# A change to a kernel

A Trainium2 kernel in raw Bass. Each change is traced through the code before it is run; then its result is given, and at the end why.

## The inputs

From the reference program:

~~~python
D_MODEL = 1024
BATCH = 1
SEQ = 512
DEPTH = 2
DEC_BATCH = 8
DEC_SEQ = 4
PAST_LEN = 1024
PAGE_SIZE = 128
N_MIXERS = 2
N_NSA = (DEPTH + 1) // 2
N_ML = DEPTH // 2
NSA_HEADS = 16
NSA_KV_HEADS = 4
NSA_HPG = NSA_HEADS // NSA_KV_HEADS
HEAD_DIM = D_MODEL // NSA_HEADS
CMP_LEN = 32
CMP_STRIDE = 16
CMP_HID = HEAD_DIM
SEL_BLK = 64
SEL_TOPK = 16
WINDOW = 512
Q_BLK = 128
FORCE_BONUS = 1e4
NSA_Q_W = NSA_HEADS * HEAD_DIM
NSA_KV_W = NSA_KV_HEADS * HEAD_DIM
NSA_IN = NSA_Q_W + 6 * NSA_KV_W + 3 * NSA_HEADS
ML_HEADS = 8
ML_DQK = D_MODEL // (2 * ML_HEADS)
ML_DV = D_MODEL // ML_HEADS
ML_CHUNK = 64
ML_QK_W = ML_HEADS * ML_DQK
ML_V_W = ML_HEADS * ML_DV
ML_IN = 2 * ML_QK_W + 2 * ML_V_W + 2 * ML_HEADS
D_FF = 4 * D_MODEL
CONV_W = 3
RMS_EPS = 1e-6
MASK_NEG = -1e30
kernel_name = "nsa_mlstm_hybrid_decode_step"
~~~

The reference program's inputs, by name, type and shape:

~~~text
x_prompt: float32 [1, 512, 1024]
x_sample: float32 [8, 4, 1024]
cache_nsa_kv: float32 [1, 80, 128, 4, 4, 64]
cache_nsa_win: float32 [1, 8, 512, 2, 4, 64]
state_mlstm_C: float32 [1, 8, 8, 128, 64]
state_mlstm_n: float32 [1, 8, 8, 64]
state_mlstm_m: float32 [1, 8, 8]
state_ffn_conv: float32 [2, 8, 2, 8192]
page_table: int32 [8, 8]
norm_g: float32 [2, 4, 1024]
w_nsa_in: float32 [1, 1024, 2608]
w_nsa_out: float32 [1, 1024, 1024]
w_cmp1: float32 [1, 2, 32, 64, 64]
w_cmp2: float32 [1, 2, 64, 64]
cmp_pos: float32 [1, 32, 2, 64]
w_ml_in: float32 [1, 1024, 3088]
b_ml_gate: float32 [1, 2, 8]
ml_head_norm: float32 [1, 1024]
w_ml_out: float32 [1, 1024, 1024]
w_ffn_up: float32 [2, 1024, 8192]
ffn_conv_w: float32 [2, 3, 8192]
ffn_conv_b: float32 [2, 8192]
w_ffn_down: float32 [2, 4096, 1024]
~~~

## The kernel

This version passes the check below. Parts that the changes do not touch are left out, as marked.

~~~python
from contextlib import ExitStack
import concourse.bass as bass
import numpy as np
from concourse import mybir
F32 = mybir.dt.float32
I32 = mybir.dt.int32
ALU = mybir.AluOpType
ACT = mybir.ActivationFunctionType
AX = mybir.AxisListType.X
P = 128
D = 1024
KT = D // P
SEQ = 512
NB, NS = 8, 4
SMP = NB * NS
T = SEQ + SMP
HALF = T // 2
# ... lines 18 to 21 left out
FLOOR = -1e26
PAST = 1024
PAGES, PAGE = 8, 128
HEADS, GROUPS, HPG, HD = 16, 4, 4, 64
ROWS = NS * HEADS
# ... lines 27 to 29 left out
MLH, DQK, DV = 8, 64, 128
TILES = [(i * P, P) for i in range(SEQ // P)] + [(SEQ, SMP)]
KVW = 1536
RING = 4
# ... lines 34 to 79 left out
class Chain:
    def __init__(self, eng, sem, base=0):
        self.eng, self.sem, self.base, self.k = eng, sem, base, 0
    def link(self, ins):
        self.k += 1
        ins.then_inc(self.sem, 1)
        self.eng.wait_ge(self.sem, self.base + self.k)
# ... lines 87 to 99 left out
NRM_ORDER = [(1, 0), (2, 0), (1, 1), (2, 1), (3, 0), (4, 0), (3, 1), (4, 1), (5, 0), (6, 0), (5, 1), (6, 1), (7, 0)]
SUM_ORDER = [(1, 0), (2, 0), (1, 1), (2, 1), (3, 0), (3, 1), (4, 0), (4, 1), (5, 0), (6, 0), (5, 1), (6, 1), (7, 0)]
GTH_ORDER = [(1, 0), (1, 1), (3, 0), (5, 0), (5, 1), (7, 0)]
# ... lines 103 to 112 stand in the diff
W_UP = [W_AO + 4, W_MO + 4]
FU = 32
FD = 16
# ... lines 116 to 138 left out
def trunk(nc, A, O, at, n_const):
    ctx = ExitStack()
    with ctx:
        def sb(name, width, dt=F32, rows=P):
            return ctx.enter_context(nc.sbuf_tensor(name, [rows, width], dt))
        def sem(name):
            return ctx.enter_context(nc.semaphore(name))
        PS = ctx.enter_context(nc.psum_tensor("PS", [P, 8, 512], F32))
        XT = sb("XT", KT * T)[:, :].rearrange("p (k t) -> p k t", k=KT)
        HTF = sb("HT", KT * T)
        HT = HTF[:, :].rearrange("p (k t) -> p k t", k=KT)
        OT = HT
        CONST = sb("CONST", n_const)
        ring = sb("ring", RING * SLOT)
        R = ring[:, :].rearrange("p (s k c) -> p s k c", s=RING, k=KT)
        NG = sb("NG", 64)
        CW = sb("CW", 384)
        CB = sb("CB", 128)
        HN = sb("HN", 8)
        POS = sb("POS", 32)
        WG = sb("WG", KT * 48)[:, :].rearrange("p (k c) -> p k c", k=KT)
        ones = sb("ones", P)
        eps = sb("eps", 1)
        turn = sb("turn", 4)
        RT = sb("RT", T)
        RR = sb("RR", T)
# ... lines 165 to 167 left out
        def const(name, dims=None, **kw):
# ... lines 169 to 171 left out
        ident = CONST[:, at["ident"][0]:at["ident"][0] + P]
# ... lines 173 to 183 left out
        SQ = arena[:, 0:KT * T].rearrange("p (k t) -> p k t", k=KT)
# ... lines 185 to 187 left out
        QT = a(KT * T, "p (n t) -> p n t", n=KT)
# ... lines 189 to 194 left out
        BP = a(8)
# ... lines 196 to 205 left out
        BC = a(496, "p (s g i j) -> p s g i j", s=2, g=2, i=4)
        SB = a(4 * 512, "p (s c) -> p s c", s=4)
        PTS = a(4 * 512, "p (s c) -> p s c", s=4)
        ST = a(4 * 6, "p (s f g) -> p s f g", s=4, f=3)
        b_ = area(ct_at)
# ... lines 211 to 216 stand in the diff
        f = area(0)
        YT = f(32 * T, "p (k t) -> p k t", k=32)
# ... lines 219 to 248 left out
        YR = arena[:, 13000:13000 + 5 * D].rearrange("p (i c) -> p i c", i=5)
        NP2 = NB // 2
        SELV = [ring[:, b * 2048:(b + 1) * 2048].rearrange("p (g c) -> p g c", g=PAGES) for b in range(2)]
        SELK = [ring[:, (2 + b) * 2048:(3 + b) * 2048].rearrange("p (g c) -> p g c", g=PAGES) for b in range(2)]
# ... lines 253 to 267 left out
        SST, SE = s_(12), s_(60)
# ... lines 269 to 282 left out
        TK = m_(120, "p (i q h) -> p i q h", i=5, q=3)
# ... lines 284 to 286 left out
        MP, DC, GB, DCT = m_(12, rows=MLH), m_(12, rows=MLH), m_(2, rows=MLH), m_(8, rows=MLH)
# ... lines 288 to 290 left out
        def in_ring(n, rows=P):
# ... lines 292 to 298 left out
        N0 = in_ring(512, NB).rearrange("p (h d) -> p h d", h=MLH)
        EXS = in_ring(256, SMP).rearrange("p (h t) -> p h t", h=MLH)
# ... lines 301 to 307 stand in the diff
        s_sqz, s_sqx = sem("s_sqz"), sem("s_sqx")
        s_dc, s_gth = sem("s_dc"), sem("s_gth")
        s_mm = sem("s_mm")
        s_qe, s_kve, s_ge, s_tk, s_tke = sem("s_qe"), sem("s_kve"), sem("s_ge"), sem("s_tk"), sem("s_tke")
        s_kvo, s_gso, s_gsi = sem("s_kvo"), sem("s_gso"), sem("s_gsi")
        s_z = sem("s_z")
        s_sil, s_sip, s_sie = sem("s_sil"), sem("s_sip"), sem("s_sie")
        s_pad, s_cvd, s_gel, s_y, s_ul = (sem(n) for n in ("s_pad", "s_cvd", "s_gel", "s_y", "s_ul"))
        s_pr, s_ev, s_ac, s_su, s_xs, s_c1, s_cva = (
            sem(n) for n in ("s_pr", "s_ev", "s_ac", "s_su", "s_xs", "s_c1", "s_cva"))
        s_ys, s_dp, s_da, s_de = (sem(n) for n in ("s_ys", "s_dp", "s_da", "s_de"))
        s_dw = [sem(f"s_down{i}") for i in range(3)]
        s_ubw = sem("s_ubw")
        s_mst, s_gte, s_qke, s_ve, s_oe, s_lg, s_row = (
            sem(n) for n in ("s_mst", "s_gte", "s_qke", "s_ve", "s_oe", "s_lg", "s_row"))
        s_rowe, s_tkm, s_tkv, s_ktm, s_kwv, s_rd = (
            sem(n) for n in ("s_rowe", "s_tkm", "s_tkv", "s_ktm", "s_kwv", "s_rd"))
        s_c0, s_c0t, s_c0e, s_n0t, s_qx = (sem(n) for n in ("s_c0", "s_c0t", "s_c0e", "s_n0t", "s_qx"))
        s_ma, s_md1, s_mex, s_md2, s_min, s_mi1, s_mit, s_md3, s_md4 = (
            sem(n) for n in ("s_ma", "s_md1", "s_mex", "s_md2", "s_min", "s_mi1", "s_mit", "s_md3", "s_md4"))
        s_ms, s_mrt, s_hv, s_mt, s_mo = (sem(n) for n in ("s_ms", "s_mrt", "s_hv", "s_mt", "s_mo"))
        s_kb, s_cu, s_cn, s_nu, s_nn, s_cst2 = (sem(n) for n in ("s_kb", "s_cu", "s_cn", "s_nu", "s_nn", "s_cst2"))
        s_cp, s_cpe, s_mlo, s_cso = (sem(n) for n in ("s_cp", "s_cpe", "s_mlo", "s_cso"))
        s_kvp, s_cjz, s_cjp = sem("s_kvp"), sem("s_cjz"), sem("s_cjp")
        s_cjl, s_slk, s_slv, s_wbk, s_wbv = ([sem(f"{n}{b}") for b in range(2)]
# ... lines 333 to 347 stand in the diff
        def fill_names(n):
            first = [("a", n, 0, a_) for a_ in range(8)]
            rest = []
            for a_ in range(8):
                rest += [("a", n, 1, a_), ("k", n, a_ // 4, a_ % 4)]
            return first, rest + [("k", n, b, q) for b in range(2) for q in (4, 5)]
        def turn_names():
            first, rest = fill_names(0)
            names = first + rest
            for p in range(NP2):
                first, rest = fill_names(p + 1) if p + 1 < NP2 else ([], [])
# ... lines 359 to 375 left out
        def turned(a_, bank):
            for g2 in range(2):
                for l2 in range(2):
                    dst = CT[64 * l2:64 * l2 + 64, a_ % 3].rearrange("p g c j -> p g (c j)")[:, g2:4:2, :]
                    src = PS[64 * g2:64 * g2 + 64, bank, l2:512:2]
                    yield g2, dst, src.rearrange("p (g x) -> p g x", g=2)
        def turned_pair(t, bank):
            for g2 in range(2):
                for l2 in range(2):
                    dst = CT[64 * l2:64 * l2 + 64, t % 3].rearrange("p g c j -> p g (c j)")[:, g2:4:2, :]
                    src = PS[64 * g2:64 * g2 + 64, bank, :].rearrange("p (g j l s) -> p l g j s", g=2, l=2, s=8)
                    yield g2, dst.rearrange("p g (j s) -> p g j s", s=8), src[:, l2]
        def head_rows(p, gp, g2, bank):
            rows = slice(64 * g2, 64 * g2 + 64)
            src = PS[rows, bank, gp * P:(gp + 1) * P].rearrange("p (x g h) -> p g h x", g=4, h=HPG)
# ... lines 391 to 741 left out
        def nsa_act(act):
# ... lines 743 to 815 left out
            def second_batch(n, heads_of):
# ... lines 817 to 827 left out
                for c in range(2):
                    last = nc.scalar.activation(GL[:, c, :, 0:NCMP], T2[:, c, :, 0:NCMP], ACT.Gelu_apprx_tanh,
                                                bias=BP[:, c:c + 1])
# ... lines 831 to 860 left out
        def nsa_dve(dve, chain):
# ... lines 862 to 891 left out
            chain.link(v.tensor_copy(BP[HD:P, 4:6], PS[0:HD, 4, 0:4:2]))
            v.tensor_tensor(BP[0:HD, 0:2], PS[0:HD, 4, 0:4:2], BP[0:HD, 4:6], ALU.add)
            v.tensor_tensor(BP[HD:P, 0:2], PS[HD:P, 4, 1:4:2], BP[HD:P, 4:6], ALU.add).then_inc(s_bpe, 1)
            compress(True, 0, 0)
            blocks(0)
# ... lines 897 to 903 stand in the diff
                    v.tensor_scalar(B2[:, n % 2, g2, :], const("negd"), sl, None, ALU.mult)
                    last = v.tensor_scalar(BC[:, n % 2, g2].rearrange("p i j -> p (i j)"), const("negc"), sl, None,
                                           ALU.mult)
                last.then_inc(s_stg, 1)
            def biased(p):
                n, i, br = PAIRS[p]
                w = unit_width(br, i)
                if p % 12 == 0:
                    dve.wait_ge(s_stg, n + 1)
                for g2 in range(2):
# ... lines 914 to 918 left out
                    bias = BC[:, n % 2, g2, i, :] if br == 0 else B2[:, n % 2, g2, (3 - i) * P:512]
                    v.tensor_tensor_reduce(out=SB[:, u % 4, 0:w], in0=PS[:, 2 * (p % 2) + g2, 0:w], in1=bias,
                                           scale=-1.0, scalar=-FLOOR, op0=ALU.add, op1=ALU.min,
                                           accum_out=ST[:, p % 4, 0, g2:g2 + 1]).then_inc(s_tt, 1)
# ... lines 923 to 935 left out
            def heads_out(n):
                dve.wait_ge(s_pv, 12 * (n + 1))
                v.tensor_copy(OT[:, n, 0:SEQ], PS[:, 6 + n % 2, :]).then_inc(s_ot, 1)
# ... lines 939 to 946 left out
                if p % 12 == 4 and p > 12 and p < NP:
                    heads_out(p // 12 - 1)
# ... lines 949 to 955 stand in the diff
                    return
                dve.wait_ge(s_jp, k + 1)
# ... lines 958 to 960 left out
                for g2, dst, src in turned_pair(t, k % 2):
                    if g2 == 1:
                        last = v.tensor_copy(dst, src)
# ... lines 964 to 969 left out
            def queries(p):
                if p >= 1:
                    dve.wait_ge(s_sqk, 3 * p)
                for gp in range(2):
                    for g2 in range(2):
# ... lines 975 to 977 left out
                        src = QT[rows, 4 * gp:4 * gp + 4, SEQ + 8 * p:SEQ + 8 * p + 8]
# ... lines 979 to 1106 left out
        def ml_loads(sp, slot):
# ... lines 1108 to 1113 left out
            sp.wait_ge(s_mm, M_MOG + 8)
            for h in range(MLH):
                sp.dma_start(C0[:, h], A["state_mlstm_C"][0, :, h].rearrange("b v d -> v b d")).then_inc(s_c0, 16)
            for q in range(4):
                sp.dma_start(NR[8 * q:8 * q + 8, :].rearrange("h (b d) -> h b d", b=2),
                             A["state_mlstm_n"][0, 2 * q:2 * q + 2].rearrange("b h d -> h b d")).then_inc(s_c0, 16)
            sp.dma_start(N0.rearrange("b h d -> b (h d)"), A["state_mlstm_n"][0].rearrange("b h d -> b (h d)"))\
                .then_inc(s_c0, 16)
            sp.wait_ge(s_cso, 16 * (MLH + 1))
            sp.wait_ge(s_mt, 1)
# ... lines 1124 to 1130 stand in the diff
                    pe.wait_ge(s_nrm, normed(4, h) + k + 1)
                    last = mm(PS[0:40, h, 0:HALF], WG[:, k, 0:40], HT[:, k, half(h)], start=(k == 0), stop=(k == KT - 1))
                last.then_inc(s_mm, 1)
# ... lines 1134 to 1146 left out
            def chunk(bank, r, mc):
                for k in range(KT):
                    for hf in range(2):
                        last = mm(PS[:, bank + hf, 0:HALF], R[:, r, k, mc * P:(mc + 1) * P],
                                  HT[:, k, hf * HALF:(hf + 1) * HALF], start=(k == 0), stop=(k == KT - 1))
                return last
            pe.wait_ge(s_gte, 4)
            for m in range(10):
# ... lines 1155 to 1161 left out
                t0, rows = TILES[i]
                r0 = k0 % RING
# ... lines 1164 to 1380 left out
        def ml_dve(dve, chain):
# ... lines 1382 to 1522 left out
            for u in range(16):
# ... lines 1524 to 1530 left out
                for h2 in range(2):
                    rows = slice(64 * h2, 64 * h2 + 64)
                    ps = PS[rows, 2 + u % 2, 260:260 + W129]
# ... lines 1534 to 1551 left out
        def ml_pool(pool):
            g = nc.gpsimd
            pool.wait_ge(s_row, 1)
            for w in range(17):
                if w >= 2:
                    pool.wait_ge(s_ma, w - 1)
                if w == 0:
                    n, t0, hs = SMP, SEQ, slice(0, 8)
                else:
                    c, hp = divmod(w - 1, 4)
                    n, t0, hs = P, c * P, slice(2 * hp, 2 * hp + 2)
# ... lines 1563 to 1602 left out
        def half(h):
            return slice(h * HALF, (h + 1) * HALF)
# ... lines 1605 to 1607 left out
        w_up = [A["w_ffn_up"][i].rearrange("(k p) c -> p k c", p=P) for i in range(DEPTH)]
        w_dn = [A["w_ffn_down"][i].rearrange("(g k p) c -> g p k c", p=P, k=KT) for i in range(DEPTH)]
        w_ml = A["w_ml_in"][0].rearrange("(k p) c -> p k c", p=P)
        w_mo = A["w_ml_out"][0].rearrange("(k p) c -> p k c", p=P)
        def halves(ap, n=T):
            return ap.rearrange("p (h c) -> p h c", h=2)
        @block.sync
        def _(sp):
            def slot(k, src):
                r = k % RING
# ... lines 1618 to 1635 stand in the diff
                    c0, w0 = (n % 2) * P + g2 * HD, ((2 * gp + g2) * HPG + h) * HD
                    sp.dma_start(R[:, n // 2, :, c0:c0 + HD], w_in[:, :, w0:w0 + HD]).then_inc(s_w[n // 2], 16)
# ... lines 1638 to 1644 stand in the diff
                        sp.dma_start(W1[64 * l2:64 * l2 + 64, c, :, r * HD:(r + 1) * HD],
                                     A["w_cmp1"][0, c].rearrange("(r l a) d h -> r l d a h", r=2, l=2)[r, l2])\
                            .then_inc(s_w1, 16)
                for b in range(2):
                    sp.dma_start(W2[64 * b:64 * b + 64, c, :], A["w_cmp2"][0, c]).then_inc(s_w1, 16)
# ... lines 1650 to 1666 left out
            def ffn_loads(l):
# ... lines 1668 to 1682 left out
                for d in range(FD):
# ... lines 1684 to 1687 left out
                    sp.dma_start(R[:, DN_RING[d % 3]], w_dn[l][d % 4, :, :, (d // 4) * 256:(d // 4 + 1) * 256])\
# ... lines 1689 to 1694 left out
        @block.tensor
        def _(pe):
            mm, tr = nc.tensor.matmul, nc.tensor.transpose
# ... lines 1698 to 1735 stand in the diff
                pe.wait_ge(s_gth, GTH_ORDER.index((idx, h)) + 1)
                sum_one(bank, h, 0, True, False)
                pe.wait_ge(s_sqz, SQZ0[idx] + 8 * h + 8)
                sum_one(bank, h, 7, False, True).then_inc(s_ss, 1)
            def z_sums(idx, banks):
                pe.wait_ge(s_gth, GTH_ORDER.index((idx, 0)) + 1)
                pe.wait_ge(s_sqz, SQZ0[idx] + 7)
                for h in range(2):
                    for k in (0, 6, 7):
                        last = sum_one(banks[h], h, k, k == 0, k == 7)
                    if h or idx == 3:
                        last.then_inc(s_ss, 1)
            def x_sum(idx, h, bank, ks):
                for k in ks:
                    pe.wait_ge(s_sqx, SQX0[idx] + 8 * h + k + 1)
# ... lines 1751 to 1760 stand in the diff
                return last
            def project():
                for n in range(8):
# ... lines 1764 to 1773 stand in the diff
                    for s in range(2):
                        arrived(W_KV + 2 * pr + s)
                    r0 = (W_KV + 2 * pr) % RING
                    for i, (t0, rows) in enumerate(TILES):
                        if m >= 8:
                            pe.wait_ge(s_kve, m - 7)
                        for k in range(KT):
                            last = mm(PS[0:rows, m % 8, :], HT[:, k, t0:t0 + rows], R[:, r0:r0 + 2, k, :],
# ... lines 1782 to 1788 stand in the diff
                        last = mm(PS[0:rows, m % 8, 0:48], HT[:, k, t0:t0 + rows], WG[:, k, 0:48],
                                  start=(k == 0), stop=(k == KT - 1))
                    last.then_inc(s_mm, 1)
# ... lines 1792 to 1829 left out
            def ffn(l):
# ... lines 1831 to 1846 left out
                for g in range(FU):
                    u = FU * l + g
                    bank = lambda j: (7 * g + j) % 8
# ... lines 1850 to 1912 left out
                for d, j in DN_ORDER:
# ... lines 1914 to 1928 left out
                    lhs = (a11, a12, s4, s3, a21, s2, a22)[j]
# ... lines 1930 to 1938 left out
            def state_rows(l):
                pe.wait_ge(s_ul, 64 * (l + 1))
                pe.wait_ge(s_da, 3 * (4 * l + 3) + 3)
                for t in range(9):
                    rows = ULS[:, 8 * t:8 * t + 8, :] if t < 8 else ULP
                    last = tr(PS[:, (4, 0, 1)[t // 4], (t % 4) * P:(t % 4 + 1) * P], rows.rearrange("p c r -> p (c r)"), ident)
                last.then_inc(s_sop, 1)
            def turn_back():
                pe.wait_ge(s_nrm, normed(7, 0) + 4)
                pe.wait_ge(s_soe, 6)
                for g in range(10):
                    i, hf = divmod(g, 2)
                    if g == 1:
# ... lines 1952 to 1963 stand in the diff
            ffn(0)
            state_rows(0)
# ... lines 1966 to 1971 left out
            z_sums(7, (5, 6))
            turn_back()
# ... lines 1974 to 1985 stand in the diff
                    nc.scalar.activation(SQ[:, k, half(h)], XT[:, k, half(h)], ACT.Square).then_inc(s_sqx, 1)
            def root(idx, h, bank):
                act.wait_ge(s_ss, summed(idx, h))
                nc.scalar.activation(RT[:, half(h)], PS[:, bank, 0:HALF], ACT.Sqrt, bias=eps[:, 0:1],
                                     scale=1.0 / D).then_inc(s_rt, 1)
            def out_chunk(m0, h, m):
                act.wait_ge(s_mm, m0 + 8 * h + m + 1)
                nc.scalar.activation(SQ[:, m, half(h)], PS[:, m % 4, 0:HALF], ACT.Square).then_inc(s_sqz, 1)
                copy(ZT[:, m, half(h)], PS[:, m % 4, 0:HALF]).then_inc(s_z, 1)
            def out_copies(idx, m0):
# ... lines 1996 to 2012 left out
                for g in range(2):
                    copy(UB[:, 32 * g:32 * (g + 1), :].rearrange("p c r -> p (c r)"), PS[:, 1 + g, :]).then_inc(s_sie, 1)
# ... lines 2015 to 2017 left out
            def last_squares(l):
                c = 4 * l + 3
                for k, h, n in ((6, 0, 1), (7, 1, 5), (6, 1, 6), (7, 0, 7)):
                    act.wait_ge(s_de, 7 * c + n)
                    nc.scalar.activation(SQ[:, k, half(h)], ZT[:, k, half(h)], ACT.Square).then_inc(s_sqz, 1)
            def project():
# ... lines 2024 to 2030 stand in the diff
                    act.wait_ge(s_mm, M_GATE + i + 1)
                    nc.scalar.activation(G[0:rows, i, :], PS[0:rows, (15 + i) % 8, 0:48], ACT.Sigmoid).then_inc(s_ge, 1)
            def ffn(l):
                cw = CW[:, :].rearrange("p (l j c) -> p l j c", l=2, j=3)
                cb = CB[:, :].rearrange("p (l c) -> p l c", l=2)
                def newest(g):
                    u = FU * l + g
                    for ag in range(2):
# ... lines 2039 to 2043 left out
                        nc.scalar.activation(CV[:, 2 * (g % 2) + ag, :], U[:, 2 * (g % 2) + ag, 2:562], ACT.Identity,
                                             bias=cb[:, l, n:n + 1], scale=cw[:, l, 2, n:n + 1]).then_inc(s_c1, 1)
# ... lines 2046 to 2060 left out
                for cp in range(4):
# ... lines 2062 to 2071 left out
                    for j, dst in ((0, P1T[0]), (3, Q7T[0]), (4, P1T[1])):
                        act.wait_ge(s_dp, 6 * c + j + 1)
                        copy(dst, PS[:, (7 * cp + j) % 8, 0:HALF]).then_inc(s_da, 1)
                last_squares(l)
            def state_rows(l):
                act.wait_ge(s_sop, l + 1)
                for g in range(3):
                    w = 512 if g < 2 else P
                    copy(SO[l][:, 512 * g:512 * g + w], PS[:, (4, 0, 1)[g], 0:w]).then_inc(s_soe, 1)
            def turn_back():
                for g in range(10):
# ... lines 2083 to 2092 stand in the diff
            ffn(0)
            for h in range(2):
                root(3, h, 5 + h)
# ... lines 2096 to 2101 left out
            act.wait_ge(s_ss, summed(7, 0))
            nc.scalar.activation(halves(RT[:, :]), PS[:, 5:7, 0:HALF], ACT.Sqrt, bias=eps[:, 0:1],
                                 scale=1.0 / D).then_inc(s_rt, 1)
            state_rows(1)
            turn_back()
        @block.vector
        def _(dve):
# ... lines 2109 to 2136 stand in the diff
                    ins = v.tensor_tensor(SQ[:, 0, half(h)], SQ[:, 0, half(h)], SQ[:, m, half(h)], ALU.add)
                    if m < 6:
                        chain.link(ins)
                    else:
                        ins.then_inc(s_gth, 1)
            def gather_pairs(idx):
                for c in (1, 2):
                    dve.wait_ge(s_sqz, SQZ0[idx] + c + 1)
                    chain.link(v.tensor_tensor(SQ[:, 0:2, :], SQ[:, 0:2, :], SQ[:, 2 * c:2 * c + 2, :], ALU.add))
                v.tensor_tensor(SQ[:, 0, :], SQ[:, 0, :], SQ[:, 1, :], ALU.add).then_inc(s_gth, 1)
# ... lines 2147 to 2161 left out
            def scaled(idx, h):
# ... lines 2163 to 2250 left out
            def ffn(l):
# ... lines 2252 to 2324 left out
                def pair_out(cp):
                    c = 4 * l + cp
                    p1, q7, q5 = P1T[0], Q7T[0], P1T[1]
                    ps = lambda j: PS[:, (7 * cp + j) % 8, 0:HALF]
# ... lines 2329 to 2340 left out
                    dve.wait_ge(s_mm, M_DN[l] + 4 * cp + 4)
                    tt(z2[:, 0:HALF], q7, ps(6), add).then_inc(s_de, 1)
                    dve.wait_ge(s_de, 7 * c + 7)
                    dve.sem_inc(s_z, 2)
                for d in range(3, FD + 1):
# ... lines 2346 to 2348 left out
                    if d == 15:
                        gather_pairs(3 + 4 * l)
# ... lines 2351 to 2357 stand in the diff
            before_ffn(0)
            ffn(0)
            before_ml()
            ml_dve(dve, chain)
# ... lines 2362 to 2365 left out
        @block.gpsimd
        def _(pool):
# ... lines 2368 to 2374 stand in the diff
            for c in range(2):
                pool.dma_start(kvo[:, :, c * 512:(c + 1) * 512], KVP[:, :, c * 512:(c + 1) * 512]).then_inc(s_kvp, 16)
# ... lines 2377 to 2381 left out
            wsi = A["cache_nsa_win"].rearrange("n b s c g d -> (n b) s (c g d)")
# ... lines 2383 to 2387 left out
            with nc.allow_non_contiguous_dma(reason="1536 gates change places"):
                for b in range(2):
                    for s in range(NS):
                        r0 = ROWS * b + HEADS * s
# ... lines 2392 to 2395 left out
            def ffn(l):
# ... lines 2397 to 2416 left out
                pool.wait_ge(s_soe, 3 * (l + 1))
# ... lines 2418 to 2422 left out
                    pool.dma_start(sp_[r], SO[l][r:P:2, 1024:1152]).then_inc(s_soo, 16)
            ffn(0)
# ... lines 2425 to 2431 stand in the diff
            pool.wait_ge(s_soo, 320)
            pool.wait_ge(s_kvp, 48)
            pool.wait_ge(s_kvo, 16 * (1 + 2 * NB))
INPUTS = ["x_prompt", "x_sample", "cache_nsa_kv", "cache_nsa_win", "state_mlstm_C", "state_mlstm_n", "state_mlstm_m",
          "state_ffn_conv", "page_table", "norm_g", "w_nsa_in", "w_nsa_out", "w_cmp1", "w_cmp2", "cmp_pos", "w_ml_in",
          "b_ml_gate", "ml_head_norm", "w_ml_out", "w_ffn_up", "ffn_conv_w", "ffn_conv_b", "w_ffn_down"]
OUTPUTS = [("y_prompt", (1, SEQ, D)), ("y_sample", (NB, NS, D)), ("nsa_kv_prompt", (1, 1, SEQ, 4, GROUPS, HD)),
# ... lines 2439 to 2443 left out
def kernel(**inputs):
# ... lines 2445 to 2449 left out
    A = {name[3:]: nc.dram_tensor(name, a.shape, mybir.dt.from_np(a.dtype), kind="ExternalInput").ap()
# ... lines 2451 to 2455 left out
~~~

## The check

Each version is built for the chip and then run in the instruction-level simulator with its race detector on. The run must end, and the outputs must be finite and agree with the reference within bounds. A version can fail by a data race, a semaphore race, a deadlock, NaN or inf, wrong values, a read of memory that it has not written, or a refusal by the build. The simulator fills memory that was never written with NaN and refuses most reads of bytes that still belong to an earlier tile. The race detector takes semaphore waits and drains, with what follows from them, as order. Queue order serves between TensorE's matmuls and transposes, except in the row-tile case below; on another engine it does not order a compute instruction's write after an earlier compute instruction's read, whatever the distance. It also counts as data races, when nothing orders them, two engines on one PSUM bank and 32-partition quadrant, reads included; two matmuls from different row tiles of one tiling mode into one bank and quadrant; and two Pool instructions in which different Q7 cores both read or both write the same 16 partitions, the cores being counted from each operand's start partition. A wait on an engine's compute instruction covers its earlier compute instructions. Most reads of SBUF or PSUM bytes last written under another tensor's name are refused, padding included.

## Change 1, to the kernel above

~~~diff
--- before.py
+++ after.py
@@ -103,10 +103,16 @@
 SQZ0 = {1: 0, 3: 16, 5: 23, 7: 39}
 SQX0 = {2: 0, 4: 16, 6: 32}
 Z0 = {1: 0, 3: 16, 5: 24, 7: 40}
+XE_ORDER = ["gains", "d0", "x0", "d1", "x1", "h0", "d2", "h1", "d3", "h2", "d4", "h3", "h4", "rest"]
+XE = {name: n + 1 for n, name in enumerate(XE_ORDER)}
+RAW = {0: 1, 1: 3, 2: 7, 3: 11, 4: 17}
+NORMAL = {0: 5, 1: 9, 2: 13, 3: 15, 4: 19}
+XQ_ORDER = ["q0", "r0", "q1", "r1", "k00", "q2", "r2", "k10", "q3", "r3", "q4", "r4", "k20", "k21", "k30", "k31", "k40"]
+XQ = {name: n + 1 for n, name in enumerate(XQ_ORDER)}
 def normed(idx, h):
-    return 8 + 8 * NRM_ORDER.index((idx, h))
+    return 8 * NRM_ORDER.index((idx, h))
 def summed(idx, h):
-    return 2 + SUM_ORDER.index((idx, h))
+    return 1 + SUM_ORDER.index((idx, h))
 W_Q, W_KV, W_AO = 0, 4, 10
 W_ML = W_AO + 4 + 32
 W_MO = W_ML + 12
@@ -211,6 +217,9 @@
         PB = b_(6 * 512, "p (s c) -> p s c", s=6)
         x_ = area(0)
         XR = x_(5 * D, "p (i c) -> p i c", i=5)
+        XD = x_(5 * P, "p (i c) -> p i c", i=5)
+        XJ = x_(D)
+        XS0 = [RT[:, 8 * q:8 * q + 5] for q in range(3)]
         x_ = area(12000)
         RNG, RHN, RPOS = x_(128), x_(128), x_(256)
         RCW, RCB = x_(384, "p (i c) -> p i c", i=3), x_(128)
@@ -301,7 +310,8 @@
         SMS = in_ring(256, SMP).rearrange("p (h t) -> p h t", h=MLH)
         CO = KM[:, 0, 0:512].rearrange("p (n g d) -> p n g d", n=4, g=2)
         gsc = nc.dram_tensor("gate_scratch", (SMP, 48), F32, kind="Internal").ap()
-        s_x, s_par, s_wg, s_w1, s_pt = sem("s_x"), sem("s_par"), sem("s_wg"), sem("s_w1l"), sem("s_pt")
+        s_x, s_x1, s_x2, s_x3 = sem("s_x"), sem("s_x1"), sem("s_x2"), sem("s_x3")
+        s_par, s_wg, s_w1, s_pt = sem("s_par"), sem("s_wg"), sem("s_w1l"), sem("s_pt")
         s_w = [sem(f"s_ring{i}") for i in range(RING)]
         s_cst, s_xp, s_xe = sem("s_cst"), sem("s_xp"), sem("s_xe")
         s_sq, s_ss, s_rt, s_nrm = sem("s_sq"), sem("s_ss"), sem("s_rt"), sem("s_nrm")
@@ -333,15 +343,14 @@
                                              for n in ("s_cjl", "s_slk", "s_slv", "s_wbk", "s_wbv"))
         s_bp, s_bpe, s_ctp, s_cte, s_cm, s_t1, s_t2, s_gl, s_kc, s_kce = (
             sem(n) for n in ("s_bp", "s_bpe", "s_ctp", "s_cte", "s_cm", "s_t1", "s_t2", "s_gl", "s_kc", "s_kce"))
-        s_stg, s_qk, s_tt, s_ex, s_sc, s_tp, s_te, s_pv, s_ot, s_nc = (
-            sem(n) for n in ("s_stg", "s_qk", "s_tt", "s_ex", "s_sc", "s_tp", "s_te", "s_pv", "s_ot", "s_nc"))
-        s_qb, s_sqk, s_snm, s_sex, s_pcn, s_at, s_ate, s_imp, s_ssc, s_spv, s_sc2 = (
-            sem(n) for n in ("s_qb", "s_sqk", "s_snm", "s_sex", "s_pcn", "s_at", "s_ate", "s_imp", "s_ssc", "s_spv",
-                             "s_sc2"))
+        s_stg, s_qk, s_tt, s_ex, s_sc, s_tp, s_te, s_pv, s_ot = (
+            sem(n) for n in ("s_stg", "s_qk", "s_tt", "s_ex", "s_sc", "s_tp", "s_te", "s_pv", "s_ot"))
+        s_qb, s_sqk, s_snm, s_sex, s_pcn, s_at, s_ate, s_imp, s_ssc, s_spv = (
+            sem(n) for n in ("s_qb", "s_sqk", "s_snm", "s_sex", "s_pcn", "s_at", "s_ate", "s_imp", "s_ssc", "s_spv"))
         s_jp, s_jd, s_ja, s_f1, s_jt, s_jo, s_gp, s_k2, s_kbd, s_kba, s_oc = (
             sem(n) for n in ("s_jp", "s_jd", "s_ja", "s_f1", "s_jt", "s_jo", "s_gp", "s_k2", "s_kbd", "s_kba", "s_oc"))
         s_sop, s_soe, s_soo = sem("s_sop"), sem("s_soe"), sem("s_soo")
-        s_fp, s_fe, s_fo = sem("s_fp"), sem("s_fe"), sem("s_fo")
+        s_fp, s_fo = sem("s_fp"), sem("s_fo")
         PAIRS = [(n, i, br) for n in range(8) for i in (0, 2, 3, 1) for br in range(3)]
         NP = len(PAIRS)
         KC0 = {0: 1600, 1: 0, 2: 1056}
@@ -897,7 +906,7 @@
             dve.wait_ge(s_ge, 5)
             dve.wait_ge(s_kce, 1)
             slopes = const("slopes")
-            fc = Chain(dve, s_nc)
+            fc = chain
             def bias_tables(n):
                 for g2 in range(2):
                     sl = slopes[:, 2 * n + g2:2 * n + g2 + 1]
@@ -949,7 +958,7 @@
             heads_out(7)
             chain.link(v.memset(QB, 0.0))
             dve.wait_ge(s_gsi, 128)
-            fc = Chain(dve, s_sc2)
+            fc = chain
             def chunk_copy(n, b, a_):
                 k = TURN["a", n, b, a_]
                 if turn_engines(("a", n, b, a_)) == "A":
@@ -1124,7 +1133,7 @@
             sp.wait_ge(s_cu, MLH)
         def ml_pe(pe, x_sum):
             mm, tr = nc.tensor.matmul, nc.tensor.transpose
-            pe.wait_ge(s_wg, 48)
+            pe.wait_ge(s_wg, 64)
             pe.wait_ge(s_soe, 3)
             for h in range(2):
                 for k in range(KT):
@@ -1618,18 +1627,12 @@
                 if k >= RING:
                     sp.wait_ge(s_mm, freed(k - RING))
                 sp.dma_start(R[:, r], src).then_inc(s_w[r], 16)
-            sp.dma_start(XR[:, 0:4, :], A["x_prompt"][0].rearrange("(i p) c -> p i c", p=P)).then_inc(s_x, 16)
-            sp.dma_start(XR[0:SMP, 4, :], A["x_sample"].rearrange("b t c -> (b t) c")).then_inc(s_x, 16)
-            sp.dma_start(CONST[:, :], A["const"]).then_inc(s_x, 16)
-            sp.dma_start(RNG[0:64, :], A["norm_g"].rearrange("l n (k p) -> (l n k) p", p=P)).then_inc(s_par, 16)
-            sp.dma_start(RHN[0:8, :], A["ml_head_norm"].rearrange("l (k p) -> (l k) p", p=P)).then_inc(s_par, 16)
-            for c in range(2):
-                for r in range(2):
-                    sp.dma_start(RPOS[8 * r:8 * r + 8, c * P:(c + 1) * P].rearrange("a (l d) -> a l d", l=2),
-                                 A["cmp_pos"][0].rearrange("(r l a) c d -> c r a l d", r=2, l=2)[c, r]).then_inc(s_par, 16)
-            sp.dma_start(RCW[:, :, :], A["ffn_conv_w"].rearrange("l j (c q) -> (l j c) q", q=P)
-                         .rearrange("(i p) q -> p i q", p=P)).then_inc(s_par, 16)
-            sp.dma_start(RCB[:, :], A["ffn_conv_b"].rearrange("l (c q) -> (l c) q", q=P)).then_inc(s_par, 16)
+            sp.dma_start(CONST[:, 0:P], A["const"][:, 0:P]).then_inc(s_x, 16)
+            sp.dma_start(XR[:, 0, :], A["x_prompt"][0, 0:P, :]).then_inc(s_x, 16)
+            sp.dma_start(RNG[0:64, :], A["norm_g"].rearrange("l n (k p) -> (l n k) p", p=P)).then_inc(s_x, 16)
+            for i, got in ((1, s_x1), (2, s_x2), (3, s_x3)):
+                sp.dma_start(XR[:, i, :], A["x_prompt"][0, i * P:(i + 1) * P, :]).then_inc(got, 16)
+            sp.dma_start(XR[0:SMP, 4, :], A["x_sample"].rearrange("b t c -> (b t) c")).then_inc(s_x3, 16)
             for n in range(8):
                 gp, h = divmod(n, HPG)
                 for g2 in range(2):
@@ -1638,7 +1641,8 @@
             sp.dma_start(WG[:, :, 0:48], w_in[:, :, 2560:2608]).then_inc(s_wg, 16)
             sp.dma_start(PT_I[0:1, :], A["page_table"].rearrange("b p -> (b p)").rearrange("(a n) -> a n", a=1))\
                 .then_inc(s_pt, 16)
-            sp.wait_ge(s_xe, 12)
+            sp.dma_start(CONST[:, P:n_const], A["const"][:, P:n_const]).then_inc(s_wg, 16)
+            sp.wait_ge(s_xe, XE["rest"])
             for c in range(2):
                 for r in range(2):
                     for l2 in range(2):
@@ -1698,38 +1702,55 @@
             def arrived(k):
                 pe.wait_ge(s_w[k % RING], loaded(k))
             def setup():
+                def raw(i):
+                    rows = TILES[i][1]
+                    for k in range(KT):
+                        out = (PS[:, 4 * (i % 2) + k // 4, (k % 4) * P:(k % 4) * P + rows] if i < 4
+                               else PS[:, 2, k * SMP:(k + 1) * SMP])
+                        last = tr(out, XR[0:rows, i, k * P:(k + 1) * P], ident[0:rows, 0:rows])
+                        if k == 3:
+                            last.then_inc(s_xp, 1)
+                    last.then_inc(s_xp, 1)
+                def normal(i):
+                    rows = TILES[i][1]
+                    pe.wait_ge(s_xe, XE["d%d" % i])
+                    for k in range(KT):
+                        out = (PS[:, 4 * (i % 2) + 2 + k // 4, (k % 4) * P:(k % 4) * P + rows] if i < 4
+                               else PS[:, 2, 256 + k * SMP:256 + (k + 1) * SMP])
+                        last = mm(out, XR[0:rows, i, k * P:(k + 1) * P], XD[0:rows, i, 0:rows], start=True, stop=True)
+                        if k == 3:
+                            last.then_inc(s_xp, 1)
+                    last.then_inc(s_xp, 1)
                 pe.wait_ge(s_x, 48)
-                for g in range(10):
-                    i, hf = divmod(g, 2)
-                    if g >= 8:
-                        pe.wait_ge(s_xe, g - 7)
-                    rows = TILES[i][1]
-                    for q in range(4):
-                        k = 4 * hf + q
-                        last = tr(PS[:, g % 8, q * 128:q * 128 + rows], XR[0:rows, i, k * P:(k + 1) * P],
-                                  ident[0:rows, 0:rows])
-                    last.then_inc(s_xp, 1)
-                pe.wait_ge(s_par, 128)
-                pe.wait_ge(s_xe, 3)
-                tr(PS[:, 2, 0:64], RNG[0:64, :], ident[0:64, 0:64])
-                tr(PS[:, 2, 64:72], RHN[0:8, :], ident[0:8, 0:8])
+                tr(PS[:, 7, 0:64], RNG[0:64, :], ident[0:64, 0:64]).then_inc(s_xp, 1)
+                raw(0)
+                pe.wait_ge(s_x1, 16)
+                raw(1)
+                normal(0)
+                pe.wait_ge(s_x2, 16)
+                pe.wait_ge(s_sq, XQ["k00"])
+                pe.wait_ge(s_xe, XE["x0"])
+                raw(2)
+                normal(1)
+                pe.wait_ge(s_x3, 32)
+                pe.wait_ge(s_sq, XQ["k10"])
+                pe.wait_ge(s_xe, XE["x1"])
+                raw(3)
+                pe.wait_ge(s_xe, XE["h0"])
+                normal(2)
+                pe.wait_ge(s_xe, XE["h1"])
+                normal(3)
+                pe.wait_ge(s_xe, XE["h2"])
+                raw(4)
+                normal(4)
+                pe.wait_ge(s_par, 112)
+                tr(PS[:, 3, 0:8], RHN[0:8, :], ident[0:8, 0:8])
                 for c in range(2):
-                    last = tr(PS[:, 2, 72 + 16 * c:88 + 16 * c],
-                              RPOS[0:16, c * P:(c + 1) * P], ident[0:16, 0:16])
-                last.then_inc(s_xp, 1)
-                pe.wait_ge(s_xe, 4)
+                    last = tr(PS[:, 3, 8 + 16 * c:24 + 16 * c], RPOS[0:16, c * P:(c + 1) * P], ident[0:16, 0:16])
+                pe.wait_ge(s_xe, XE["h3"])
                 for q in range(3):
-                    tr(PS[:, 3, q * 128:(q + 1) * 128], RCW[:, q, :], ident)
-                tr(PS[:, 3, 384:512], RCB[:, :], ident).then_inc(s_xp, 1)
-            def first_sum():
-                pe.wait_ge(s_cst, 1)
-                pe.wait_ge(s_xe, 12)
-                for c in range(4):
-                    pe.wait_ge(s_sq, c + 1)
-                    for k in (2 * c, 2 * c + 1):
-                        for hf in range(2):
-                            last = mm(PS[:, hf, 0:HALF], ones[:, :], SQ[:, k, half(hf)], start=(k == 0), stop=(k == KT - 1))
-                last.then_inc(s_ss, 1)
+                    tr(PS[:, 7, q * 128:(q + 1) * 128], RCW[:, q, :], ident)
+                tr(PS[:, 7, 384:512], RCB[:, :], ident).then_inc(s_xp, 1)
             def sum_one(bank, h, k, first, done):
                 return mm(PS[:, bank, 0:HALF], ones[:, :], SQ[:, k, half(h)], start=first, stop=done)
             def z_sum(idx, h, bank):
@@ -1751,10 +1772,8 @@
                     last = sum_one(bank, h, k, k == 0, k == KT - 1)
                 if KT - 1 in ks:
                     last.then_inc(s_ss, 1)
-            def chunk(bank, lhs, src, scaled=None):
+            def chunk(bank, lhs, src):
                 for k in range(KT):
-                    if scaled is not None:
-                        pe.wait_ge(s_nrm, scaled + k + 1)
                     for hf in range(2):
                         last = mm(PS[:, bank + hf, 0:HALF], lhs(k), src[:, k, hf * HALF:(hf + 1) * HALF],
                                   start=(k == 0), stop=(k == KT - 1))
@@ -1764,10 +1783,15 @@
                     gp, h = divmod(n, 4)
                     if n % 2 == 0:
                         arrived(n // 2)
-                    if n >= 4:
+                    if n == 0:
+                        pe.wait_ge(s_xe, XE["h4"])
+                    elif n < 4:
+                        pe.wait_ge(s_xe, XE["rest"])
+                    if n < 4:
+                        pe.wait_ge(s_sq, XQ["k21" if n == 0 else "k40"])
+                    else:
                         pe.wait_ge(s_qe, n - 3)
-                    chunk(2 * (n % 4), lambda k: R[:, n // 2, k, (n % 2) * P:(n % 2 + 1) * P], HT,
-                          0 if n == 0 else None).then_inc(s_mm, 1)
+                    chunk(2 * (n % 4), lambda k: R[:, n // 2, k, (n % 2) * P:(n % 2 + 1) * P], HT).then_inc(s_mm, 1)
                 pe.wait_ge(s_qe, 8)
                 m = 0
                 for pr in range(3):
@@ -1782,7 +1806,7 @@
                                       start=(k == 0), stop=(k == KT - 1))
                         last.then_inc(s_mm, 1)
                         m += 1
-                pe.wait_ge(s_wg, 16)
+                pe.wait_ge(s_wg, 32)
                 for i, (t0, rows) in enumerate(TILES):
                     pe.wait_ge(s_kve, m - 7)
                     for k in range(KT):
@@ -1952,12 +1976,11 @@
                         pe.wait_ge(s_nrm, normed(7, 0) + 8)
                     t0, rows = TILES[i]
                     if g >= 8:
-                        pe.wait_ge(s_fe, g - 7)
+                        pe.wait_ge(s_soe, g - 1)
                     for q in range(4):
                         last = tr(PS[0:rows, g % 8, q * P:(q + 1) * P], XT[:, 4 * hf + q, t0:t0 + rows], ident)
                     last.then_inc(s_fp, 1)
             setup()
-            first_sum()
             project()
             nsa_pe(pe)
             out_product(W_AO, 1, ((s_ot, 8), (s_jd, TURN_D[-1]), (s_ja, TURN_A[-1])))
@@ -1974,12 +1997,35 @@
         @block.scalar
         def _(act):
             copy = nc.scalar.copy
-            def first_squares():
-                for c in range(4):
-                    nc.scalar.activation(SQ[:, 2 * c:2 * c + 2, :], XT[:, 2 * c:2 * c + 2, :], ACT.Square).then_inc(s_sq, 1)
-                act.wait_ge(s_ss, 1)
-                nc.scalar.activation(halves(RT[:, :]), PS[:, 0:2, 0:HALF], ACT.Sqrt, bias=eps[:, 0:1],
-                                     scale=1.0 / D).then_inc(s_rt, 1)
+            def setup():
+                def root_sum(i):
+                    rows = TILES[i][1]
+                    pe_got = ((s_x, 48), (s_x1, 16), (s_x2, 16), (s_x3, 32), (s_x3, 32))[i]
+                    act.wait_ge(*pe_got)
+                    nc.scalar.activation(XJ[0:rows, :], XR[0:rows, i, :], ACT.Square, accum_out=XS0[0][0:rows, i:i + 1])\
+                        .then_inc(s_sq, 1)
+                    act.wait_ge(s_sq, XQ["q%d" % i])
+                    nc.scalar.activation(XS0[1][0:rows, i:i + 1], XS0[0][0:rows, i:i + 1], ACT.Sqrt, bias=eps[0:rows, 0:1],
+                                         scale=1.0 / D).then_inc(s_sq, 1)
+                def kept(i, hf):
+                    t0, rows = TILES[i]
+                    act.wait_ge(s_xp, RAW[i] + hf + 1)
+                    if i < 4:
+                        copy(XT[:, 4 * hf:4 * hf + 4, t0:t0 + rows],
+                             PS[:, 4 * (i % 2) + hf, :].rearrange("p (k t) -> p k t", k=4)).then_inc(s_sq, 1)
+                    else:
+                        act.wait_ge(s_xp, NORMAL[4] + 2)
+                        copy(XT[:, :, t0:t0 + rows], PS[:, 2, 0:256].rearrange("p (k t) -> p k t", k=8)).then_inc(s_sq, 1)
+                act.wait_ge(s_cst, 1)
+                root_sum(0)
+                root_sum(1)
+                kept(0, 0)
+                root_sum(2)
+                kept(1, 0)
+                root_sum(3)
+                root_sum(4)
+                for i, hf in ((2, 0), (2, 1), (3, 0), (3, 1), (4, 0)):
+                    kept(i, hf)
             def x_squares(idx, h, ks):
                 for k in ks:
                     act.wait_ge(s_nrm, normed(idx - 1, h) + k + 1)
@@ -2024,7 +2070,7 @@
                 for n in range(8):
                     act.wait_ge(s_mm, M_Q + n + 1)
                     if n == 0:
-                        act.wait_ge(s_xe, 12)
+                        act.wait_ge(s_xe, XE["rest"])
                     nc.scalar.activation(halves(QT[:, n, :]), PS[:, 2 * (n % 4):2 * (n % 4) + 2, 0:HALF], ACT.Copy,
                                          scale=HD ** -0.5).then_inc(s_qe, 1)
                 for i, (t0, rows) in enumerate(TILES):
@@ -2083,10 +2129,8 @@
                     i, hf = divmod(g, 2)
                     rows = TILES[i][1]
                     act.wait_ge(s_fp, g + 1)
-                    copy(YR[0:rows, i, hf * 512:(hf + 1) * 512], PS[0:rows, g % 8, :]).then_inc(s_fe, 1)
-            act.wait_ge(s_cst, 1)
-            act.wait_ge(s_xe, 12)
-            first_squares()
+                    copy(YR[0:rows, i, hf * 512:(hf + 1) * 512], PS[0:rows, g % 8, :]).then_inc(s_soe, 1)
+            setup()
             project()
             nsa_act(act)
             out_copies(1, M_AO0)
@@ -2109,28 +2153,48 @@
             v = nc.vector
             chain = Chain(dve, s_dc)
             def setup():
-                for g in range(10):
-                    i, hf = divmod(g, 2)
+                def diagonal(i):
+                    rows = TILES[i][1]
+                    dve.wait_ge(s_sq, XQ["r%d" % i])
+                    chain.link(v.reciprocal(XS0[2][0:rows, i:i + 1], XS0[1][0:rows, i:i + 1]))
+                    v.tensor_scalar(XD[0:rows, i, 0:rows], ident[0:rows, 0:rows], XS0[2][0:rows, i:i + 1], None, ALU.mult)\
+                        .then_inc(s_xe, 1)
+                def kept(i):
+                    dve.wait_ge(s_xp, RAW[i] + 2)
+                    v.tensor_copy(XT[:, 4:8, i * P:(i + 1) * P], PS[:, 4 * (i % 2) + 1, :].rearrange("p (k t) -> p k t", k=4))\
+                        .then_inc(s_xe, 1)
+                def scaled_tile(i):
                     t0, rows = TILES[i]
-                    dve.wait_ge(s_xp, g + 1)
-                    v.tensor_copy(XT[:, 4 * hf:4 * hf + 4, t0:t0 + rows],
-                                  PS[:, g % 8, :].rearrange("p (k t) -> p k t", k=4)[:, :, 0:rows]).then_inc(s_xe, 1)
-                dve.wait_ge(s_xp, 11)
-                v.tensor_copy(NG[:, :], PS[:, 2, 0:64])
-                v.tensor_copy(HN[:, :], PS[:, 2, 64:72])
-                v.tensor_copy(POS[:, :], PS[:, 2, 72:104]).then_inc(s_xe, 1)
-                dve.wait_ge(s_xp, 12)
-                v.tensor_copy(CW[:, :], PS[:, 3, 0:384])
-                v.tensor_copy(CB[:, :], PS[:, 3, 384:512]).then_inc(s_xe, 1)
+                    for hf in range(2):
+                        dve.wait_ge(s_xp, NORMAL[i] + hf + 1)
+                        ps = PS[:, 4 * (i % 2) + 2 + hf, :].rearrange("p (k t) -> p k t", k=4)
+                        last = v.tensor_tensor(HT[:, 4 * hf:4 * hf + 4, t0:t0 + rows], ps,
+                                               NG[:, 4 * hf:4 * hf + 4].unsqueeze(2).to_broadcast([P, 4, rows]), ALU.mult)
+                    last.then_inc(s_xe, 1)
+                dve.wait_ge(s_xp, 1)
+                v.tensor_copy(NG[:, :], PS[:, 7, 0:64]).then_inc(s_xe, 1)
+                diagonal(0)
+                kept(0)
+                diagonal(1)
+                kept(1)
+                dve.wait_ge(s_xe, XE["gains"])
+                scaled_tile(0)
+                diagonal(2)
+                scaled_tile(1)
+                diagonal(3)
+                scaled_tile(2)
+                diagonal(4)
+                scaled_tile(3)
+                dve.wait_ge(s_xp, NORMAL[4] + 2)
+                v.tensor_tensor(HT[:, :, SEQ:T], PS[:, 2, 256:512].rearrange("p (k t) -> p k t", k=8),
+                                NG[:, 0:8].unsqueeze(2).to_broadcast([P, 8, SMP]), ALU.mult).then_inc(s_xe, 1)
+                dve.wait_ge(s_xp, 22)
+                v.tensor_copy(HN[:, :], PS[:, 3, 0:8])
+                v.tensor_copy(POS[:, :], PS[:, 3, 8:40])
+                v.tensor_copy(CW[:, :], PS[:, 7, 0:384])
+                v.tensor_copy(CB[:, :], PS[:, 7, 384:512]).then_inc(s_xe, 1)
             def gain(idx, k):
                 return NG[:, 8 * idx + k:8 * idx + k + 1]
-            def first_scaled():
-                dve.wait_ge(s_rt, 1)
-                chain.link(v.reciprocal(RR[:, :], RT[:, :]))
-                dve.wait_ge(s_xe, 12)
-                for k in range(KT):
-                    v.scalar_tensor_tensor(out=HT[:, k, :], in0=XT[:, k, :], scalar=gain(0, k), in1=RR[:, :],
-                                           op0=ALU.mult, op1=ALU.mult).then_inc(s_nrm, 1)
             def gather(idx, h, ms):
                 for m in ms:
                     dve.wait_ge(s_sqz, SQZ0[idx] + 8 * h + m + 1)
@@ -2351,7 +2415,6 @@
                     if d % 4 == 0:
                         pair_out(d // 4 - 1)
             setup()
-            first_scaled()
             project()
             nsa_dve(dve, chain)
             dve.wait_ge(s_kvo, 16 * (1 + 2 * NB))
@@ -2368,7 +2431,15 @@
             g = nc.gpsimd
             g.memset(ones[:, :], 1.0)
             g.memset(eps[:, :], EPS).then_inc(s_cst, 1)
-            pool.wait_ge(s_xe, 12)
+            pool.dma_start(RHN[0:8, :], A["ml_head_norm"].rearrange("l (k p) -> (l k) p", p=P)).then_inc(s_par, 16)
+            for c in range(2):
+                for r in range(2):
+                    pool.dma_start(RPOS[8 * r:8 * r + 8, c * P:(c + 1) * P].rearrange("a (l d) -> a l d", l=2),
+                                   A["cmp_pos"][0].rearrange("(r l a) c d -> c r a l d", r=2, l=2)[c, r]).then_inc(s_par, 16)
+            pool.dma_start(RCW[:, :, :], A["ffn_conv_w"].rearrange("l j (c q) -> (l j c) q", q=P)
+                           .rearrange("(i p) q -> p i q", p=P)).then_inc(s_par, 16)
+            pool.dma_start(RCB[:, :], A["ffn_conv_b"].rearrange("l (c q) -> (l c) q", q=P)).then_inc(s_par, 16)
+            pool.wait_ge(s_xe, XE["rest"])
             g.memset(CJ[:, :, :], 0.0).then_inc(s_cjz, 1)
             pool.wait_ge(s_kve, 15)
             kvo = O["nsa_kv_prompt"].rearrange("n b s c g d -> (n b s) (c g d)").rearrange("(i p) c -> p i c", p=P)
@@ -2425,7 +2496,7 @@
             pool.wait_ge(s_soo, 160)
             ml_pool(pool)
             ffn(1)
-            pool.wait_ge(s_fe, 10)
+            pool.wait_ge(s_soe, 16)
             pool.dma_start(O["y_prompt"][0].rearrange("(i p) c -> p i c", p=P), YR[:, 0:4, :]).then_inc(s_fo, 16)
             pool.dma_start(O["y_sample"].rearrange("b s c -> (b s) c"), YR[0:SMP, 4, :]).then_inc(s_fo, 16)
             pool.wait_ge(s_fo, 32)
~~~

### Trace

1. The hunks in order.
- New tables `XE`, `XQ`, `RAW`, `NORMAL`; `normed` drops by 8, `summed` by 1.
- New arena views `XD`, `XJ`; `XS0` lives in `RT`.
- New semaphores `s_x1`..`s_x3`; `s_nc`, `s_sc2`, `s_fe` removed.
- Both `fc` become `chain` on `s_dc`.
- `ml_pe` waits `s_wg` 64.
- Sync loads are split; the rest of `CONST` increments `s_wg`.
- PE `setup` is rewritten over banks 0 to 7; `first_sum` goes.
- PE `chunk` loses the `s_nrm` waits; `project` gets new waits; `s_wg` 32.
- `turn_back` counts on `s_soe`.
- ACT `setup` replaces `first_squares`.
- DVE `setup` is rewritten; `first_scaled` goes.
- Pool issues the parameter loads on `s_par` and waits `s_soe` 16.

2. Counts of `s_xp`. Gains transpose 1; raw(0) 2,3; raw(1) 4,5; normal(0) 6,7; raw(2) 8,9; normal(1) 10,11; raw(3) 12,13; normal(2) 14,15; normal(3) 16,17; raw(4) 18,19; normal(4) 20,21; last 22. `RAW[i] + hf + 1` gives 2,3 / 4,5 / 8,9 / 12,13, and `NORMAL[i] + hf + 1` gives 6,7 / 10,11 / 14,15 / 16,17. For i below 4 the increment at `k == 3` ends the first bank. For i = 4 both readers wait `NORMAL[4] + 2` = 21. These agree.

3. DVE increments `s_xe` in the order gains, d0, x0, d1, x1, h0, d2, h1, d3, h2, d4, h3, h4, rest, which is `XE_ORDER`; gains=1, d0=2, x0=3, d1=4, x1=5, h0=6, d2=7, h1=8, d3=9, h2=10, d4=11, h3=12, h4=13, rest=14. ACT increments `s_sq`: q0=1, r0=2, q1=3, r1=4, k00=5, q2=6, r2=7, k10=8, q3=9, r3=10, q4=11, r4=12, k20=13, k21=14, k30=15, k31=16, k40=17. This matches `XQ_ORDER`.

4. DMA semaphores. `s_x` has three DMAs and every wait is 48. `s_x3` has two, waits are 32. `s_par` has 1+4+1+1 = 7 DMAs, 112. `s_wg` has `WG` and the `CONST` rest, wait 32; the later `ml_pe` value rises by 16 in step. No printed wait takes a partial count. `normed` and `summed` lose exactly the 8 and the 1 increments that were removed. The `s_rt` increment of `first_squares` also goes; its later waits are left out.

5. Is there a cycle? PE normal(0) needs d0, which needs r0, which needs `s_x` and `s_cst`. raw(2) needs k00 (`s_xp` 2) and x0 (`s_xp` 3). raw(3) needs k10 (`s_xp` 4, after `s_x2`) and x1 (`s_xp` 5). h0 needs 7, d2 needs r2, h1 needs 11, d3 needs r3, h2 needs 15, d4 needs r4, which ACT reaches before kept(2,0). h3 needs 17, h4 21, rest 22, and 22 needs h3. Each wait points at something issued earlier, so `setup` ends.

6. PSUM reuse in `setup`. raw(0): banks 0,1; raw(1): 4,5; normal(0): 2,3; normal(1): 6,7.
- Bank 7 held the gains; normal(1) waits d1=4, which covers the DVE copy at 1.
- raw(2) into 0,1 waits k00 and x0; raw(3) into 4,5 waits k10 and x1.
- normal(2) into 2,3 waits h0; normal(3) into 6,7 waits h1.
- raw(4) and normal(4) into bank 2 follow the wait on h2. The `RHN` and `RPOS` transposes into bank 3 are covered by h2 as well; bank 7 waits h3.
All these reuses are ordered.

7. Row tiles. raw(4) and normal(4) both contract over 32 partitions from partition 0, the same row tile. The bank 3 transposes start at partition 0 too, so no bank receives writes from two different row tiles.

8. Bank 2 after normal(4). ACT, kept(4,0):
`act.wait_ge(s_xp, NORMAL[4] + 2)`, then `copy(XT[:, :, t0:t0 + rows], PS[:, 2, 0:256]...)`.
DVE:
`dve.wait_ge(s_xp, NORMAL[4] + 2)`, then `v.tensor_tensor(HT[:, :, SEQ:T], PS[:, 2, 256:512]...)`.
Both read bank 2 on all 128 partitions. Is one ordered after the other? The last DVE wait on `s_sq` is r4=12 in diagonal(4); k40 is 17. The DVE waits on `s_xp` up to 21 inherit PE's waits on `s_sq`, at most k10=8. ACT waits on no `s_xe` in `setup`; through `s_xp` 21 it inherits PE's wait d4=11, while h4 is 13. The first later ACT wait on `s_xe` is in `project`, after the copy. The chain link in diagonal(4) orders only DVE against itself. The Trainium skill, PSUM — Partial Sum Buffer, states that ScalarE and VectorE reads on one bank and quadrant collide even at disjoint columns. The check counts this pair, reads included. Two engines access bank 2 with no order between them, and both are released by the same increment.

9. ACT neighbours in `root_sum`. Square i writes `XJ`; Square i+1 writes it again. Between them stands `act.wait_ge(s_sq, XQ["q%d" % i])`, which orders the two writes and the accumulator read by `Sqrt`. Each `accum_out` goes to its own column; whether the builder starts the accumulator at zero is something the Trainium skill does not say, and the verdict does not rest on it. `eps` is covered by `s_cst` 1. DVE reads `XS0[1]` after r_i, and `chain.link` orders the reciprocal before `tensor_scalar`. DVE reads `ident` and `NG` after `s_xp` 1 and `XE["gains"]`.

10. Space and operands. `XR` 5120 + `XD` 640 + `XJ` 1024 = 6784 words, below the view at 12000. `tensor_tensor` has one PSUM input and a broadcast SBUF input. The matmul outputs are at most 128 columns inside one bank. The semaphore count is unchanged, three added and three removed.

11. PE `project`. n=0 writes banks 0,1 after h4 (all of `HT`) and k21, the last ACT reads there. n=1 to 3 write banks 2 to 7 after rest and k40=17, which covers k30 and k31. `QT` writes over the arena wait rest, which follows `s_xp` 22 and so the PE reads of `RNG`.

12. `turn_back`. `s_soe` stands at 6 after two `state_rows`; copy g brings it to 7+g. For g=8 the wait is 7, copy 0 of bank 0; for g=9 it is 8. Pool's 16 = 6+10. Readers of the later `CONST` part are left out; PE's `s_wg` 32 precedes the gate matmuls.

13. Weighing. Counts, cycle and bank reuse close. The finding of step 8 is present on every schedule, since no wait links k40 and h4, and it lies in `setup`, ahead of anything in the unprinted parts. The forecast is a data race: a PSUM bank conflict between ScalarE and VectorE on bank 2.

Verdict before the run: it fails with a data race (chance of passing: 6 in 100).

### Result

The version failed with a data race.

~~~text
PsumBankConflict: PSUM bank conflict (core 0): Activation READ(PS) and the earlier DVE READ(PS) both use PSUM bank 2, partitions 0-31, and nothing orders them: the earlier instruction is DVE instruction #22 and engine Activation is only synchronized with DVE instructions through #19.
Prior Instruction I-13868 : DVE TensorTensor wait:S[s_xp]>=21 out=[dt.float32@HT_set+512:[[4352, 128], [544, 8], [1, 32]]] in=[dt.float32@PS_set+1280:[[4096, 128], [1, 256]], dt.float32@NG_set:[[64, 128], [1, 8], [0, 32]]] op=AluOpType.mult  update:S[s_xe]++1
Current Instruction I-10664 : ACT TensorCopy wait:S[s_xp]>=21 out=[dt.float32@XT_set+512:[[4352, 128], [544, 8], [1, 32]]] in=[dt.float32@PS_set+1024:[[4096, 128], [1, 256]]]  update:S[s_sq]++1
~~~

## Trying a fix

Step 8 found this fault: the ACT TensorCopy waiting `s_xp` 21 is `kept(4, 0)`, and the earlier DVE TensorTensor is the h4 multiply, instruction #22, beyond the #19 that Activation is synchronized with. ACT must wait for `XE["h4"]` before reading bank 2.

~~~diff
--- before.py
+++ after.py
@@ -2016,4 +2016,5 @@
                     else:
                         act.wait_ge(s_xp, NORMAL[4] + 2)
+                        act.wait_ge(s_xe, XE["h4"])
                         copy(XT[:, :, t0:t0 + rows], PS[:, 2, 0:256].rearrange("p (k t) -> p k t", k=8)).then_inc(s_sq, 1)
                 act.wait_ge(s_cst, 1)
~~~

The DVE read of bank 2 raises `s_xe` to 13, so the ACT copy now follows it. No cycle arises: h4 needs r4, which ACT issues before every copy of tiles 2 to 4, and PE needs no ACT copy after k10 before `s_xp` 21. No count changes. The remaining risk is a fault hidden so far, such as a left-out `s_rt` wait or a reader of the later `CONST` columns. Chance of passing: 82 in 100.

The patched version passed the check.

The pass confirms that one wait closes the reported conflict and that no second fault shows in the check; the patched version was not run on a chip. It cures the fault: the copy of the sample tile follows DVE's read of bank 2. Given up is the overlap of those two reads. The `s_xp` 21 wait kept beside it is already implied by h4. The try says that ACT must wait; an order the other way, with DVE waiting for `XQ["k40"]` before its read of bank 2, would also separate the pair. The later `s_rt` waits, and the readers of the later `CONST` part other than `bias_tables`, stand in left-out lines.

## Why change 1 failed

The deciding rule is in the check and in the Trainium skill, PSUM — Partial Sum Buffer: two engines on one bank and quadrant collide, reads and disjoint columns included. Before the change no such pair existed, because in `setup` DVE alone read the transposes' banks. By that page a chip is harmed when the reads overlap in time: status 1004 and wrong read data (not run).

The trace in hindsight. Step 8 decided it, with the pair, the bank and the missing order. One sentence of step 12 is too broad: not all readers of the later `CONST` part are left out, since `bias_tables` is printed reading `slopes`, `negd` and `negc` behind `dve.wait_ge(s_ge, 5)`, which follows the gate matmuls and so PE's `s_wg` 32.

Step 4 left the later `s_rt` waits to left-out lines, and step 12 the remaining readers of the later `CONST` part. Step 10 assumed the layout of the unprinted `area` helper, and step 9 left the accumulator's start value open. The patched version adds one wait only and passed, so these doubts are settled for the simulator, not for the chip. The trace named no second fault, and the run showed none.

To carry over. When a change lets ScalarE and VectorE both access one PSUM bank in the same 32-partition quadrant, for instance to read two PE results packed there, check that waits order one access after the other, directly or through another engine. A shared wait on the producer does not separate them, even at disjoint columns.
